# A change to a kernel

A Trainium2 kernel in Tile. Each change is traced through the code before it is run; then its result is given, and at the end why.

## The inputs

From the reference program:

~~~python
D_MODEL = 2048
BATCH = 1
SEQ = 256
DEPTH = 1
GRID_W = 64
CTX_LEN = 256
N_MIXERS = 4
ALPHA = (2.0 * DEPTH) ** 0.25
BETA = (8.0 * DEPTH) ** -0.25
Q_BLOCK = 128
ROPE_THETA = 10000.0
LN_EPS = 1e-6
RMS_EPS = 1e-6
N_MOD = 6
HEAD_DIM = 128
GQA_HEADS = D_MODEL // HEAD_DIM
GQA_KV_HEADS = GQA_HEADS // 4
GQA_GROUP = GQA_HEADS // GQA_KV_HEADS
GQA_QKV = (GQA_HEADS + 2 * GQA_KV_HEADS) * HEAD_DIM
DIFF_HEADS = D_MODEL // (2 * HEAD_DIM)
POOL_WINDOWS = (2, 4, 8, 16)
POOL_GROUP = D_MODEL // len(POOL_WINDOWS)
N_GROUPS = 4
EXPERTS_PER_GROUP = 4
N_EXPERTS = N_GROUPS * EXPERTS_PER_GROUP
TOP_K = 2
EXPERT_FF = 3 * D_MODEL // 8
kernel_name = "hybrid_interleaved_diffusion_trunk"
_drawn_inputs = setup_inputs
def setup_inputs(seed: int = 0) -> dict:
    key = jax.random.key(seed)
    ks = iter(jax.random.split(key, 32))
    d, L = D_MODEL, DEPTH
    nA, nB, nC, nD = _n_uses(0), _n_uses(1), _n_uses(2), _n_uses(3)
    def nrm(shape, std):
        return jax.random.normal(next(ks), shape, jnp.float32) * std
    return {
        'x': nrm((BATCH, SEQ, d), 1.0),
        'c': nrm((BATCH, d), 1.0),
        'ctx': nrm((BATCH, CTX_LEN, d), 1.0),
        'c_ctx': nrm((d,), 1.0),
        'mod_w': nrm((L, d, N_MOD * d), 0.5 * d ** -0.5),
        'mod_b': nrm((L, N_MOD * d), 0.02),
        'ln_g': 1.0 + nrm((L, 2, d), 0.05),
        'ln_b': nrm((L, 2, d), 0.02),
        'rt_grp_w': nrm((L, d, N_GROUPS), d ** -0.5),
        'rt_grp_b': nrm((L, N_GROUPS), 0.01),
        'rt_exp_w': nrm((L, d, N_EXPERTS), d ** -0.5),
        'rt_exp_b': nrm((L, N_EXPERTS), 0.01),
        'ex_w_gate': nrm((L, N_EXPERTS, d, EXPERT_FF), d ** -0.5),
        'ex_w_up': nrm((L, N_EXPERTS, d, EXPERT_FF), d ** -0.5),
        'ex_w_down': nrm((L, N_EXPERTS, EXPERT_FF, d), BETA * EXPERT_FF ** -0.5),
        'conv_in_w': nrm((nA, d, 3 * d), d ** -0.5),
        'conv_w': nrm((nA, 3, d), 3 ** -0.5),
        'conv_out_w': nrm((nA, d, d), BETA * d ** -0.5),
        'pool_w': nrm((nB, len(POOL_WINDOWS), POOL_GROUP, POOL_GROUP), BETA * POOL_GROUP ** -0.5),
        'pool_scale': 1.0 + nrm((nB, d), 0.1),
        'gqa_qkv_w': nrm((nC, d, GQA_QKV), d ** -0.5),
        'gqa_qk_norm': 1.0 + nrm((nC, 2, HEAD_DIM), 0.05),
        'gqa_out_w': nrm((nC, GQA_HEADS * HEAD_DIM, d), BETA * d ** -0.5),
        'diff_qkv_w': nrm((nD, d, 3 * d), d ** -0.5),
        'diff_lambda': nrm((nD, 4, HEAD_DIM), 0.1),
        'diff_subln': 1.0 + nrm((nD, 2 * HEAD_DIM), 0.05),
        'diff_out_w': nrm((nD, d, d), BETA * d ** -0.5),
    }
def setup_inputs(seed=0):
    import zlib
    import numpy as np
    out = dict(_drawn_inputs(seed))
    spreads = {}
    factors = {'mod_b': 3.306, 'rt_grp_b': 64.0, 'rt_exp_b': 46.954}
    for name, (base, spread) in spreads.items():
        noise = np.random.default_rng([zlib.crc32(name.encode()), seed]).standard_normal(out[name].shape)
        drawn = base * np.exp(spread * noise) if base else spread * noise
        out[name] = __import__('jax').numpy.asarray(drawn.astype(out[name].dtype))
    for name, factor in factors.items():
        out[name] = (out[name] * factor).astype(out[name].dtype)
    return out
~~~

## The kernel

This version passes the check below. Parts that the changes do not touch are left out, as marked.

~~~python
import os
from contextlib import ExitStack
import concourse.bass as bass
import concourse.tile as tile
from concourse import mybir
from concourse.masks import make_identity
from concourse._compat import with_exitstack
F32 = mybir.dt.float32
F32R = mybir.dt.float32r
BF16 = mybir.dt.bfloat16
I32 = mybir.dt.int32
AF = mybir.ActivationFunctionType
ALU = mybir.AluOpType
AX = mybir.AxisListType
ET = mybir.EngineType
PSUM = bass.MemoryType.PSUM
P = 128
D = 2048
KT = D // P
T = 256
FF = 768
NE = 16
ALPHA = 2.0 ** 0.25
EPS = 1e-6
BIG = 1.0e30
RING = 6
ACC_GROUPS = 4
YB = 4
DRIP = (1, 6, 3)
EXTRA = [0, 0, 2, 4, 6]
KGS = [2, 2, 4, 4, 4]
BEFORE = 2
EARLY = 3
AT = 1
QS = {2: ((0, 0), (2, 1), (1, 0), (3, 1)), 3: ((0, 1), (1, 1), (2, 0), (3, 1)), 4: ((0, 1), (1, 1), (2, 1), (3, 1))}
CG = 8
CAPS = [32, 128, 128, 128, 64, 64, 64] + [32] * 9
SEQ = [0, 15, 14, 1, 13, 12, 2, 11, 10, 3, 9, 4, 8, 5, 6, 7]
GROUPS = [[0], [15, 14, 13, 12], [1], [2], [11, 10, 9, 8], [3], [4, 5], [6, 7]]
PREPARE = {14: 2, 13: 3, 12: 4, 11: 5, 9: 6, 8: 7}
XG = [1, 0, 0, 0, 0, 0, 1, 0]
OVER_K = 2
NOV = NE * OVER_K
KSET = (1, 3)
PIECES = [(0, 512), (512, 512), (1024, 512), (1536, 256), (1792, 256)]
def packs():
    out = []
    for cap in (32, 64):
        rs, k = [r for r in SEQ if CAPS[r] == cap], P // cap
        out += [(rs[i : i + k] + [None] * k)[:k] for i in range(0, len(rs), k)]
    return out
@with_exitstack
def trunk_kernel(
    ctx: ExitStack,
    tc: tile.TileContext,
    x: bass.AP,
    c: bass.AP,
    mod_w: bass.AP,
    mod_b: bass.AP,
    ln_g: bass.AP,
    ln_b: bass.AP,
    rt_grp_w: bass.AP,
    rt_grp_b: bass.AP,
    rt_exp_w: bass.AP,
    rt_exp_b: bass.AP,
    ex_w_gate: bass.AP,
    ex_w_up: bass.AP,
    ex_w_down: bass.AP,
    conv_in_w: bass.AP,
    conv_w: bass.AP,
    conv_out_w: bass.AP,
    out: bass.AP,
):
    nc = tc.nc
    V, S, G, TE = nc.vector, nc.scalar, nc.gpsimd, nc.tensor
    const = ctx.enter_context(tc.tile_pool(name="const", bufs=1))
    ring = ctx.enter_context(tc.tile_pool(name="ring", bufs=RING))
    psum = ctx.enter_context(tc.tile_pool(name="psum", bufs=2, space=PSUM))
    p1_ctx = tc.tile_pool(name="p1", bufs=1)
    p1 = p1_ctx.__enter__()
    def mm_tile(name):
        return psum.tile([P, 512], F32, tag="mm", bufs=6, name=name)
    def aux_tile(name):
        return psum.tile([P, 512], F32, tag="aux", bufs=2, name=name)
    loads = []
    tiles = {}
    state, tenant = {"issued": 0, "ring": 0}, {}
    wide = {}
    def place(name, half, shape, dt=F32):
        return const.tile(shape, dt, tag=f"place{half}", name=name)
    def add_load(fn):
        loads.append(fn)
        return len(loads) - 1
    def get(i):
        while state["issued"] < min(len(loads), i + RING + 2):
            n = state["issued"]
            j = (n - wide["from"]) % (RING + 2)
            slot = j if wide["from"] <= n < wide["to"] and j < 2 else 2 + state["ring"] % RING
            if tenant.get(slot, wide["free"] if slot < 2 else -1) >= i:
                break
            tenant[slot] = n
            if slot < 2:
                w = place(f"w{n}", slot, [P, 2 * D])[:, :3072]
            else:
                w = ring.tile([P, 3072], F32, tag="w", name=f"w{n}")
                state["ring"] += 1
            loads[n](w)
            tiles[n] = w
            state["issued"] += 1
        return tiles[i]
    def rows(ap):
        return ap.rearrange("(t p) c -> p t c", p=P)
    mod_w0 = mod_w[0]
    cin = conv_in_w[0].rearrange("(t p) (a c) -> p a t c", p=P, a=3)
    cout = conv_out_w[0]
    def expert_loads(e, pieces=None):
        gu, dn = [], []
        one = (lambda src: src[0][e : e + 1]) if isinstance(e, int) else (lambda src: src[0][bass.ds(e, 1)])
        for q in range(4):
            for src in (ex_w_gate, ex_w_up):
                def fn(w, src=src, q=q):
                    s = one(src)[:, q * 512 : (q + 1) * 512, :]
                    nc.sync.dma_start(w, s.rearrange("o (p j) f -> p (o j f)", j=4))
                gu.append(add_load(fn))
        if pieces is None:
            for i in range(4):
                def fn(w, hf=i // 2, c0=i % 2 * 3072):
                    s = one(ex_w_down)[:, hf * 384 : hf * 384 + 384, :]
                    nc.sync.dma_start(w, s.rearrange("o (p j) f -> p (o j f)", j=3)[:, c0 : c0 + 3072])
                dn.append(add_load(fn))
            return gu, dn
        for c0, n in pieces:
            def fn(w, c0=c0, n=n):
                for hf in range(2):
                    s = one(ex_w_down)[:, hf * 384 : hf * 384 + 384, c0 : c0 + n]
                    nc.sync.dma_start(
                        w[:, hf * 3 * n : (hf + 1) * 3 * n].rearrange("p (j c) -> p j c", c=n),
                        s.rearrange("o (p j) f -> p (o j) f", j=3)
                    )
            dn.append((add_load(fn), c0, n))
        return gu, dn
    T1 = const.tile([P, P], F32, name="T1")
    T2 = const.tile([P, P], F32, name="T2")
    S.dma_start(T1[96:112, :], c.rearrange("o (t p) -> (o t) p", p=P))
    S.dma_start(T1[0:96, :], mod_b.rearrange("o (t p) -> (o t) p", p=P))
    S.dma_start(T2[0:32, :], ln_g[0].rearrange("a (t p) -> (a t) p", p=P))
    S.dma_start(T2[32:64, :], ln_b[0].rearrange("a (t p) -> (a t) p", p=P))
    S.dma_start(T2[64:112, :], conv_w[0].rearrange("a (t p) -> (a t) p", p=P))
    ident = const.tile([P, P], F32, name="ident")
    make_identity(nc, ident)
    selG = const.tile([P, 1], F32, name="selG")
    V.memset(selG, 0.0)
    for g in range(4):
        V.memset(selG[32 * g : 32 * g + 1, :], 1.0)
    onesF = p1.tile([P, 1], F32, name="onesF")
    V.memset(onesF, 1.0)
    def pad(n):
        const.tile([P, n], F32, name=f"pad{n}")
    xt = const.tile([P, 2, D], F32, name="xt")
    for h in range(2):
        S.dma_start(xt[:, h, :], x[0, h * P : (h + 1) * P, :])
    pt = aux_tile("pt1")
    TE.transpose(pt[:, :112], T1[:112, :], ident[:112, :112])
    T1t = p1.tile([P, 112], F32, name="T1t")
    V.tensor_copy(T1t[:, :], pt[:, :112])
    modbT = T1t[:, :96]
    sT = const.tile([P, KT], F32, name="sT")
    S.activation(sT[:, :], T1t[:, 96:112], AF.Silu)
    pt = aux_tile("pt2")
    TE.transpose(pt[:, :112], T2[:112, :], ident[:112, :112])
    T2t = const.tile([P, 112], F32, name="T2t")
    V.tensor_copy(T2t[:, :], pt[:, :112])
    m5, m5_sums = {}, []
    G4 = const.tile([P, KT], F32, name="G4")
    B3 = const.tile([P, KT], F32, name="B3")
    GB = const.tile([P, 2, KT], F32, name="GB")
    rsum = const.tile([P, 20], F32, name="rsum")
    lrow = const.tile([P, T], F32, name="lrow")
    modT = p1.tile([P, 6, KT], F32, name="modT")
    eps = const.tile([P, 1], F32, name="eps")
    V.memset(eps, EPS)
    def row_bcast(ps, src, n, r0):
        for i in range(4):
            TE.matmul(ps[:, i * P : (i + 1) * P], ident[:n, r0 + i : r0 + i + 1].to_broadcast([n, P]), src[:n, :],
                      start=True, stop=True)
    pending, queue = [], []
    def mod_load(m, c0, n, t0, nt):
        def load(w):
            nc.sync.dma_start(
                w[:, : nt * n].rearrange("p (t c) -> p t c", c=n),
                rows(mod_w0[t0 * P : (t0 + nt) * P, m * D + c0 : m * D + c0 + n]),
            )
        return load
    def gemv_cols(m, c0, n, on_vector=False):
        box = {}
        nb, k0 = n // P, c0 // P
        def late():
            pt = aux_tile(f"gc{m}_{c0}")
            for i in range(nb):
                TE.transpose(pt[:, i * P : (i + 1) * P], box["r"][:, i * P : (i + 1) * P], ident)
            sm = const.tile([P, 4], F32, tag="gsum", bufs=2, name=f"gs{m}_{c0}")
            V.tensor_reduce(out=sm[:, :nb], in_=pt[:, :n].rearrange("p (i c) -> p i c", i=nb)[:, :, :: 1 if on_vector else 32],
                            axis=AX.X, op=ALU.add)
            V.scalar_tensor_tensor(
                out=modT[:, m, k0 : k0 + nb], in0=sm[:, :nb], scalar=1.0 if m in (1, 4) else 0.0,
                in1=modbT[:, m * KT + k0 : m * KT + k0 + nb], op0=ALU.add, op1=ALU.add)
        per = min(KT, 3072 // n)
        for t0 in range(0, KT, per):
            nt = min(per, KT - t0)
            def work(w, t0=t0, nt=nt):
                if t0 == 0 and not on_vector:
                    box["ps"] = aux_tile(f"gv{m}_{c0}")
                for k in range(nt):
# ... lines 214 to 218 left out
                    elif kt == 0:
                        def fn(ws=ws):
                            box["r"] = p1.tile([P, 512], F32, tag="rows", bufs=2, name=f"rows{m}{c0}")
                            S.mul(box["r"][:, :n], ws, sT[:, 0:1])
                        queue.append(fn)
                    else:
                        def fn(ws=ws, kt=kt):
                            V.scalar_tensor_tensor(out=box["r"][:, :n], in0=ws, scalar=sT[:, kt : kt + 1],
                                                   in1=box["r"][:, :n], op0=ALU.mult, op1=ALU.add)
                            if kt == KT - 1:
                                pending.append(late)
                        queue.append(fn)
                if t0 + nt == KT and not on_vector:
                    box["r"] = p1.tile([P, 512], F32, tag="rows", bufs=2, name=f"rows{m}{c0}")
                    S.copy(box["r"][:, :n], box["ps"][:, :n])
                    pending.append(late)
            yield mod_load(m, c0, n, t0, nt), work
    def gemv_rows(m, q, dst, tile_fn, done):
# ... lines 237 to 252 left out
    def gemv_vector(q, dst):
        def finish():
            o = slice(32 * q, 32 * q + 32)
            V.tensor_tensor(out=dst[o], in0=dst[o], in1=bias_rows[2][o], op=ALU.add)
            ps = aux_tile(f"gb2{q}")
            TE.matmul(ps[:, :], onesF.to_broadcast([P, P]), dst, start=True, stop=True)
            S.copy(dst, ps[:, :])
        for t0, nt in ((0, 6), (6, 6), (12, 4)):
            def work(w, t0=t0, nt=nt):
                for k in range(nt):
                    def fn(ws=w[:, k * 512 : (k + 1) * 512], kt=t0 + k):
                        if kt == 0:
                            S.mul(dst, ws, sT[:, 0:1])
                            return
                        V.scalar_tensor_tensor(out=dst, in0=ws, scalar=sT[:, kt : kt + 1], in1=dst, op0=ALU.mult, op1=ALU.add)
                        if kt == KT - 1:
                            pending.append(finish)
                    queue.append(fn)
            yield mod_load(2, q * 512, 512, t0, nt), work
    def finish_rows(m, q, dst):
        ps = aux_tile(f"gb{m}{q}")
        TE.matmul(ps[:, :], selG.to_broadcast([P, P]), dst, start=True, stop=True)
        S.copy(dst, ps[:, :])
    bias_rows = {}
    for m, pool in ((2, p1), (5, const)):
        bias_rows[m] = pool.tile([P, 512], F32, name=f"bias{m}")
        G.memset(bias_rows[m], 0.0)
        S.dma_start(bias_rows[m][0:128:32, :], mod_b[0, m * D : (m + 1) * D].rearrange("(q c) -> q c", c=512))
    io_i = const.tile([P, NE], I32, name="io_i")
    G.iota(io_i, pattern=[[1, NE]], base=0, channel_multiplier=0)
    io16 = const.tile([P, NE], F32, name="io16")
    V.tensor_copy(io16, io_i)
    first4 = const.tile([P, 4], F32, name="first4")
    V.tensor_scalar(out=first4, in0=io16[:, :4], scalar1=-1.0, scalar2=4.0, op0=ALU.mult, op1=ALU.add)
    kb = const.tile([P, NE], F32, name="kb")
    V.tensor_scalar(out=kb, in0=io16, scalar1=-1.0, scalar2=15.0, op0=ALU.mult, op1=ALU.add)
    V.memset(kb[:, 0:1], 100000.0)
    ones = const.tile([P, P], BF16, name="ones")
    V.memset(ones, 1.0)
    tri = const.tile([P, P], BF16, name="tri")
    V.memset(tri, 1.0)
    G.affine_select(out=tri, in_=tri, pattern=[[1, P]], compare_op=ALU.is_gt, fill=0.0, base=0, channel_multiplier=-1)
    sel20 = const.tile([P, 20], F32, name="sel20")
# ... lines 296 to 298 left out
    rb = const.tile([P, 20], F32, name="rb")
    S.dma_start(rb[:, 0:4], rt_grp_b.to_broadcast([P, 4]))
    S.dma_start(rb[:, 4:20], rt_exp_b.to_broadcast([P, 16]))
    rtw = p1.tile([P, KT, 32], F32, name="rtw")
# ... lines 303 to 305 left out
    ii = p1.tile([P, P], I32, tag="rows", bufs=2, name="ii_128")
    G.iota(ii, pattern=[[1, P]], base=1, channel_multiplier=0)
    iota = const.tile([P, P], F32, name="iota")
    V.tensor_copy(iota, ii)
    ii = p1.tile([P, NOV], I32, tag="rows", bufs=2, name="ii_ov")
    G.iota(ii, pattern=[[1, NOV]], base=1, channel_multiplier=0)
    io32 = const.tile([P, NOV], F32, name="io32")
    V.tensor_copy(io32, ii)
    one_f = const.tile([P, NOV], F32, name="one_f")
    V.memset(one_f, 1.0)
    over_cap = const.tile([P, OVER_K, NE], F32, name="over_cap")
# ... lines 317 to 319 left out
    def big_tile(name):
        return const.tile([P, 1536], F32, tag="acc", bufs=ACC_GROUPS, name=name)
# ... lines 322 to 325 left out
    def make_h(k0, nk):
        for pr in range(nk // 2):
# ... lines 328 to 332 left out
            for k in range(2):
# ... lines 334 to 337 left out
                ht = p1.tile([P, T], F32, tag="e", bufs=3, name=f"ht{kt}")
                S.activation(ht, src, AF.Identity, bias=sh, scale=sc)
                V.tensor_sub(hlo[:, kt, :], ht, hhi[:, kt, :].bitcast(F32))
    def split(src, n, name):
        hi = p1.tile([P, 1024], F32R, tag="whi", bufs=2, name=f"hi{name}")
        lo = p1.tile([P, 1024], F32R, tag="wlo", bufs=2, name=f"lo{name}")
        S.copy(hi[:, :n], src)
        V.tensor_sub(lo[:, :n], src, hi[:, :n].bitcast(F32))
        n = 2 if len(queue) > 3 else 1
        for fn in queue[:n]:
            fn()
        del queue[:n]
        return hi, lo
    carry = []
    def emit(high, low):
        high()
        old = carry[:]
        carry.clear()
        for fn in old:
            fn()
        carry.append(low)
    def emit_all():
        old = carry[:]
        carry.clear()
        for fn in old:
            fn()
    def cin_step(k0, nk, g, pss, first, last, then=None, hook=None):
        n = nk * 256
        def load(w):
            wv = w[:, : 3 * n].rearrange("p (a t c) -> p a t c", a=3, c=256)
            for a in range(3):
                nc.sync.dma_start(wv[:, a], cin[:, a, k0 : k0 + nk, g * 256 : (g + 1) * 256])
        def work(w):
            if first:
                pss.extend(mm_tile(f"ci{k0}_{g}{a}") for a in range(3))
            for a in range(3):
                hi, lo = split(w[:, a * n : (a + 1) * n], n, f"c{k0}_{g}{a}")
                if a == 1 and hook:
                    hook()
                def products(a, w_, parts, low):
                    for b in range(2):
                        for k in range(nk):
                            o = k * 256 + b * P
                            for i, h_ in enumerate(parts):
                                TE.matmul(pss[a][:, b * T : (b + 1) * T], w_[:, o : o + P], h_[:, k0 + k, :],
                                          start=first and not low and (b, k, i) == (0, 0, 0),
                                          stop=last and low and (b, k) == (1, nk - 1))
                def low(a=a, lo=lo):
                    products(a, lo, (hhi,), True)
                    if a == 2 and then:
                        then(pss)
                emit(lambda: products(a, hi, (hhi, hlo), False), low)
        return load, work
    def conv_group(g, gb, gc, val):
        u = p1.tile([P, 2, T], F32, tag="e", bufs=3, name=f"u{g}")
        V.tensor_mul(u.rearrange("p b t -> p (b t)"), val, gc)
        v = p1.tile([P, 2, T], F32, tag="e", bufs=3, name=f"v{g}")
        for b in range(2):
            ct = g * 2 + b
            w = [T2t[:, 64 + j * KT + ct : 64 + j * KT + ct + 1] for j in range(3)]
            S.mul(v[:, b, :], u[:, b, :], w[1])
            V.scalar_tensor_tensor(out=v[:, b, 1:], in0=u[:, b, : T - 1], scalar=w[0], in1=v[:, b, 1:],
                                   op0=ALU.mult, op1=ALU.add)
            V.scalar_tensor_tensor(out=v[:, b, : T - 1], in0=u[:, b, 1:], scalar=w[2], in1=v[:, b, : T - 1],
                                   op0=ALU.mult, op1=ALU.add)
        vf = v.rearrange("p b t -> p (b t)")
        V.tensor_mul(vf, vf, gb)
        yh = p1.tile([P, 2, T], F32R, tag="yhi", bufs=YB, name=f"yh{g}")
        yl = p1.tile([P, 2, T], F32R, tag="ylo", bufs=YB, name=f"yl{g}")
        S.copy(yh.rearrange("p b t -> p (b t)"), vf)
        V.tensor_sub(yl.rearrange("p b t -> p (b t)"), vf, yh.rearrange("p b t -> p (b t)").bitcast(F32))
        yhi[g], ylo[g] = yh, yl
    accs = [big_tile(f"acc{g}").rearrange("p (a t) -> p a t", a=3) for g in range(ACC_GROUPS)]
    mod2b = p1.tile([P, D], F32, name="mod2b")
    stats = const.tile([P, 2, 4, 6], F32, name="stats")
    def acc_step(i, g, hook=None):
        def then(pss):
            for a in range(3):
                if i == 0:
                    S.copy(accs[g][:, a, :], pss[a][:, :])
                else:
                    V.tensor_add(accs[g][:, a, :], accs[g][:, a, :], pss[a][:, :])
            if i == len(KGS) - 1:
                conv_group(g, accs[g][:, 0, :], accs[g][:, 1, :], accs[g][:, 2, :])
        return cin_step(sum(KGS[:i]), KGS[i], g, [], True, True, then, hook)
    def full_steps(g):
        def then(pss):
            gcs = p1.tile([P, 512], F32, tag="e", bufs=3, name=f"gcs{g}")
            S.copy(gcs, pss[1][:, :])
            conv_group(g, pss[0][:, :], gcs, pss[2][:, :])
        pss = []
        return [cin_step(kg * 4, 4, g, pss, kg == 0, kg == 3, then if kg == 3 else None) for kg in range(4)]
    rp = {}
    def router_prep():
        flush()
        V.tensor_mul(G4, T2t[:, 0:16], modT[:, 4, :])
        V.tensor_mul(B3, T2t[:, 32:48], modT[:, 4, :])
        V.tensor_add(B3, B3, modT[:, 3, :])
        t3 = p1.tile([P, KT, 32], F32, tag="rows", bufs=2, name="rtB")
        sums = const.tile([P, 40], F32, name="rsums")
        V.tensor_tensor(out=t3, in0=rtw, in1=B3[:, :, None].to_broadcast([P, KT, 32]), op=ALU.mult)
        V.tensor_reduce(out=sums[:, 0:20], in_=t3[:, :, 0:20].rearrange("p k c -> p c k"), axis=AX.X, op=ALU.add)
        V.tensor_tensor(out=rtw, in0=rtw, in1=G4[:, :, None].to_broadcast([P, KT, 32]), op=ALU.mult)
        V.tensor_reduce(out=sums[:, 20:40], in_=rtw[:, :, 0:20].rearrange("p k c -> p c k"), axis=AX.X, op=ALU.add)
        def late():
            ps = aux_tile("rsum")
            TE.matmul(ps[:, 0:40], onesF.to_broadcast([P, P]), sums, start=True, stop=True)
            V.tensor_add(rb, rb, ps[:, 0:20])
            V.tensor_copy(rsum, ps[:, 20:40])
            pt = aux_tile("gbT")
            TE.transpose(pt[:KT, 0:P], G4, ident)
            TE.transpose(pt[:KT, P : 2 * P], B3, ident)
            mask = const.tile([KT, 8], F32, name="gbmask")
            V.tensor_reduce(out=mask[:, 0:4], in_=ident[:KT, :KT].rearrange("k (q r) -> k r q", r=4), axis=AX.X, op=ALU.add)
            V.tensor_reduce(out=mask[:, 4:8], in_=ident[:KT, :KT].rearrange("k (q r) -> k q r", r=4), axis=AX.X, op=ALU.add)
            ps = aux_tile("gbP")
            for s in range(2):
                m = p1.tile([KT, 512], F32, tag="e", bufs=3, name=f"gbm{s}")
                V.tensor_tensor(
                    out=m.rearrange("k (j r a) -> k j r a", j=4, r=4),
                    in0=pt[:KT, s * P : (s + 1) * P].rearrange("k (a j) -> k j a", j=4)[:, :, None, :].to_broadcast([KT, 4, 4, 32]),
                    in1=mask[:, None, 0:4, None].to_broadcast([KT, 4, 4, 32]), op=ALU.mult)
                for j in range(4):
                    TE.matmul(ps[:, (s * 4 + j) * 4 : (s * 4 + j) * 4 + 4], m[:, j * P : (j + 1) * P], mask[:, 4:8],
                              start=True, stop=True)
            V.tensor_copy(GB.rearrange("p s (q j) -> p s q j", j=4), ps[:, 0:32].rearrange("p (s j q) -> p s q j", s=2, j=4))
        pending.append(late)
    def router_part(j):
        if j == 0:
            rp["lps"] = aux_tile("lps")
        for pr in range(2):
            ps = mm_tile(f"tT{j}{pr}")
            for k in range(2):
                kt = j * 4 + pr * 2 + k
                for h in range(2):
                    TE.transpose(ps[:, k * T + h * P : k * T + (h + 1) * P], xt[:, h, kt * P : (kt + 1) * P], ident)
            tt = p1.tile([P, 512], F32, tag="e", bufs=3, name=f"tt{j}{pr}")
            if pr == 0:
                S.copy(tt, ps[:, :])
            else:
                V.tensor_copy(tt, ps[:, :])
            for k in range(2):
                kt = j * 4 + pr * 2 + k
                g = kt % 4
                TE.matmul(rp["lps"][32 * g : 32 * g + 32, :T], rtw[:, kt, :], tt[:, k * T : (k + 1) * T],
                          start=kt < 4, stop=kt >= 12)
        if j == 3:
            V.tensor_copy(lrow, rp["lps"][:, :T])
    def cout_steps(half):
        def step(qt, j, pso):
            def load(w):
                nc.sync.dma_start(
                    w[:, :2048].rearrange("p (t c) -> p t c", c=512),
                    rows(cout[qt * 512 : (qt + 1) * 512, j * 512 : (j + 1) * 512]),
                )
            def products(pr, w_, ys, low):
                for k in range(2):
                    for h in range(2):
                        for i, y in enumerate(ys):
                            TE.matmul(pso[h][:, :], y[:, k, h * P : (h + 1) * P], w_[:, k * 512 : (k + 1) * 512],
                                      start=not low and (qt % 2, pr, k, i) == (0, 0, 0, 0),
                                      stop=low and (qt % 2, pr, k) == (1, 1, 1))
            def finish():
                if half and j > 0:
                    router_part(j - 1)
                for h in range(2):
                    xs = xt[:, h, j * 512 : (j + 1) * 512]
                    tmp = p1.tile([P, 512], F32, tag="e", bufs=3, name=f"t{half}{j}{h}")
                    V.tensor_mul(tmp, pso[h][:, :], mod2b[:, j * 512 : (j + 1) * 512])
                    if half == 0:
                        V.scalar_tensor_tensor(out=xs, in0=xs, scalar=ALPHA, in1=tmp, op0=ALU.mult, op1=ALU.add)
                    else:
                        V.tensor_add(xs, xs, tmp)
                        V.bn_stats(stats[:, h, j, :], xs)
                if half and j == 3:
                    router_part(3)
            def work(w):
                if qt % 2 == 0:
                    pso.extend(mm_tile(f"co{half}{j}{h}") for h in range(2))
                for pr in range(2):
                    hi, lo = split(w[:, pr * 1024 : (pr + 1) * 1024], 1024, f"o{qt}{j}{pr}")
                    yh, yl = yhi[qt * 2 + pr], ylo[qt * 2 + pr]
                    def low(pr=pr, lo=lo, yh=yh):
                        products(pr, lo, (yh,), True)
                        if qt % 2 and pr:
                            finish()
                    emit(lambda: products(pr, hi, (yh, yl), False), low)
            return load, work
        out = []
        for j in range(4):
            pso = []
            out += [step(qt, j, pso) for qt in (2 * half, 2 * half + 1)]
        return out
    def flush():
        while queue:
            queue.pop(0)()
        old = pending[:]
        pending.clear()
        for fn in old:
            fn()
    def h_mods(i):
        c0, n = sum(KGS[:i]) * P, KGS[i] * P
        return list(gemv_cols(0, c0, n)) + list(gemv_cols(1, c0, n))
    def h_hook(i):
        def fn():
            flush()
            make_h(sum(KGS[:i]), KGS[i])
        return fn
    def mods(m, q):
        if m == 5:
            if q == 0:
                t0, t1 = big_tile("m5_0"), big_tile("m5_1")
                m5.update({i: t0[:, i * 512 : (i + 1) * 512] for i in range(3)})
                m5[3], m5["spare"] = t1[:, :512], t1[:, 512:]
            o = m5[q]
            return list(gemv_rows(m, q, o, mm_tile, lambda: m5_sums.append(lambda: finish_rows(m, q, o))))
        q, on_vector = QS[m][q]
        if m == 2:
            o = mod2b[:, q * 512 : (q + 1) * 512]
            if on_vector:
                return list(gemv_vector(q, o))
            return list(gemv_rows(m, q, o, aux_tile, lambda: pending.append(lambda: finish_rows(m, q, o))))
        return list(gemv_cols(m, q * 512, 512, on_vector))
    def merge(a, b):
        out, nb = [], 0
        for i, st in enumerate(a):
            out.append(st)
            while nb < (i + 1) * len(b) // len(a):
                out.append(b[nb])
                nb += 1
        return out
    steps = h_mods(0) + [(None, lambda w: h_hook(0)())]
    late = [st for m in (2, 3, 4) for q in range(4) for st in mods(m, q)]
    last = [st for q in range(4) for st in mods(5, q)]
    NK = len(KGS)
    for i in range(NK):
        nxt = h_mods(i + 1) if i < NK - 1 else []
        nxt += late[sum(EXTRA[:i]) : sum(EXTRA[: i + 1])]
        steps += merge([acc_step(i, g) for g in range(ACC_GROUPS - 1)], nxt)
        steps += [acc_step(i, ACC_GROUPS - 1, h_hook(i + 1) if i < NK - 1 else None)]
    late = late[sum(EXTRA) :]
    rest = []
    for g in range(ACC_GROUPS, CG):
        fs = last_cin = full_steps(g)
        if g == ACC_GROUPS:
            fs = fs[:2] + [(None, lambda w: flush())] + cout_steps(0) + fs[2:]
        rest += fs
    steps += merge(rest[:-BEFORE], late) + [(None, lambda w: router_prep())]
    steps += merge(rest[-BEFORE:] + cout_steps(1), last[:EARLY]) + [(None, lambda w: emit_all())]
    todo, tail = [], []
    for dst, sts in ((todo, steps), (tail, last[EARLY:])):
        for load, work in sts:
            dst.append((add_load(load) if load else None, work))
    ld_exp = {0: expert_loads(0)}
    wide["free"] = todo[max(i for i, st in enumerate(steps) if st in last_cin)][0]
    wide["from"] = wide["free"] + 1 + RING
    wide["to"] = ld_exp[0][0][-1]
    for i, work in todo:
        old = pending[:]
        work(get(i) if i is not None else None)
        for fn in old:
            if fn in pending:
                pending.remove(fn)
                fn()
    p1_ctx.__exit__(None, None, None)
    def drip(n):
        for i, work in tail[:n]:
            work(get(i))
        del tail[:n]
    def ln_scalars(mv, rs, st):
        for h in range(2):
            V.bn_aggr(mv[:, h, :], st[:, h].rearrange("p a b -> p (a b)"))
        S.activation(rs, mv[:, :, 1], AF.Sqrt, bias=eps[:, :])
        V.reciprocal(rs, rs)
    xn = xt
    pad(40)
    mv1 = const.tile([P, 2, 2], F32, name="mv1")
    rs1 = const.tile([P, 2], F32, name="rs1")
    ln_scalars(mv1, rs1, stats)
    mu1 = mv1[:, :, 0]
    nmr1 = const.tile([P, 2], F32, name="nmr1")
    V.scalar_tensor_tensor(out=nmr1, in0=mu1, scalar=-1.0, in1=rs1, op0=ALU.mult, op1=ALU.mult)
    def normalize(tmps):
        for q in range(4):
            for h in range(2):
                o = xt[:, h, q * 512 : (q + 1) * 512]
                t = tmps[h][:, q % 2 * 512 : q % 2 * 512 + 512]
                ov, tv = o.rearrange("x (p j) -> x j p", j=4), t.rearrange("x (j p) -> x j p", j=4)
                if h == 0:
                    V.tensor_scalar(out=tv, in0=ov, scalar1=mu1[:, 0:1], scalar2=rs1[:, 0:1], op0=ALU.subtract,
                                    op1=ALU.mult)
                    S.copy(o, t)
                else:
                    S.activation(tv, ov, AF.Identity, bias=nmr1[:, 1:2], scale=rs1[:, 1:2])
                    G.tensor_copy(o, t)
    M = const.tile([P, 2, NE], F32, name="M")
    Wt = const.tile([P, 2, NE], F32, name="Wt")
    posR = const.tile([P, 2, NE], F32, name="posR")
    WR = const.tile([P, 2, NE], F32, name="WR")
    eid = const.tile([P, NE], F32, name="eid")
    eid_i = const.tile([P, NE], I32, name="eid_i")
    cntR = const.tile([P, NE], F32, name="cntR")
    WHY = "the values are the indices of experts, 0..15"
    def expert_id(r):
        return nc.values_load(eid_i[0:1, r : r + 1], engines=[ET.SP], min_val=0, max_val=NE - 1,
                              skip_runtime_bounds_check_because=WHY)
    with tc.tile_pool(name="p2", bufs=1) as p2:
        sums = {}
        def acc():
            if "acc" not in sums:
                sums["acc"] = place("acc", 0, [P, 2, D])
            return sums["acc"]
        sp0 = big_tile("parts")
        sp1 = big_tile("parts1")
        parts = [(a.bitcast(F32R), b.bitcast(F32R)) for a, b in (
            (sp0[:, 0:512], sp0[:, 512:1024]), (sp0[:, 1024:1536], sp1[:, 0:512]), (sp1[:, 512:1024], sp1[:, 1024:1536]))]
        turn_of = {"n": 0, "y": 0}
        def split(src, n):
            hi, lo = parts[turn_of["n"] % 3]
            turn_of["n"] += 1
            S.copy(hi[:, :n], src)
            V.tensor_sub(lo[:, :n], src, hi[:, :n].bitcast(F32))
            return hi, lo
        T2a = p2.tile([P, P], F32, name="T2a")
        def y_tile():
            turn_of["y"] += 1
            return m5["spare"][:, turn_of["y"] % 2 * 512 : turn_of["y"] % 2 * 512 + 512]
        def residual():
            S.mul(T2a[:112, :], T2[:112, :], ALPHA)
            for q in range(4):
                for i, r0 in ((0, 0), (1, 32)):
                    ps = aux_tile(f"lr0{i}{q}")
                    row_bcast(ps, T2a, 112, r0 + q * 4)
                    for h in range(2):
                        o = acc()[:, h, q * 512 : (q + 1) * 512]
                        if i == 0:
                            V.tensor_tensor(out=o.rearrange("x (p j) -> x p j", j=4),
                                            in0=xn[:, h, q * 512 : (q + 1) * 512].rearrange("x (j p) -> x p j", j=4),
                                            in1=ps[:, :].rearrange("x (p j) -> x p j", j=4), op=ALU.mult)
                        else:
                            V.tensor_add(o, o, ps[:, :])
        rows_g, rows_b = [], []
        def last_rows():
            for dst, r0 in ((rows_g, KT), (rows_b, 32 + KT)):
                t = p2.tile([P, D], F32, tag="xg1" if r0 == KT else "xg0", name=f"rows{r0}")
                dst.extend(t[:, q * 512 : (q + 1) * 512] for q in range(4))
                for q in range(4):
                    ps = aux_tile(f"lr1{q}{r0}")
                    row_bcast(ps, T2, 112, r0 + q * 4)
                    S.copy(dst[q], ps[:, :])
        def sum_m5():
            for fn in m5_sums:
                fn()
        inc = p2.tile([P, NOV], F32, name="ov_inc")
        nov_i = p2.tile([P, 1], I32, name="nov_i")
        oe_i = p2.tile([P, NOV], I32, name="oe_i")
        ov_ctr = p2.tile([P, 1], F32, name="ov_ctr")
        def overflow_list():
            act = p2.tile([P, OVER_K, NE], F32, name="ov_act")
            V.tensor_tensor(out=act, in0=cntR[:, None, :].to_broadcast([P, OVER_K, NE]), in1=over_cap, op=ALU.is_gt)
            actf = act.rearrange("p k r -> p (k r)")
            V.tensor_tensor_scan(out=inc, data0=one_f, data1=actf, initial=0.0, op0=ALU.mult, op1=ALU.add)
            V.tensor_copy(nov_i, inc[:, NOV - 1 : NOV])
            V.tensor_mul(inc, inc, actf)
            osel = p2.tile([P, 1024], F32, tag="xg1", name="osel").rearrange("p (i j) -> p i j", j=NOV)
            V.tensor_tensor(out=osel, in0=inc[:, None, :].to_broadcast([P, NOV, NOV]),
                            in1=io32[:, :, None].to_broadcast([P, NOV, NOV]), op=ALU.is_equal)
            e2 = p2.tile([P, OVER_K, NE], F32, name="e2")
            V.tensor_copy(e2, eid[:, None, :].to_broadcast([P, OVER_K, NE]))
            V.tensor_tensor(out=osel, in0=osel,
                            in1=e2.rearrange("p k r -> p (k r)")[:, None, :].to_broadcast([P, NOV, NOV]), op=ALU.mult)
            oe = p2.tile([P, NOV], F32, name="oe")
            V.tensor_reduce(out=oe, in_=osel, axis=AX.X, op=ALU.add)
            V.tensor_copy(oe_i, oe)
            V.memset(ov_ctr, 0.0)
        fs = p2.tile([P, 2, len(PIECES), 6], F32, name="fs")
        mv2 = p2.tile([P, 2, 2], F32, name="mv2")
        rs2 = p2.tile([P, 2], F32, name="rs2")
        def stats2(c0, n):
            for i, (a, m) in enumerate(PIECES):
                if c0 <= a < c0 + n:
                    for h in range(2):
                        V.bn_stats(fs[:, h, i, :], acc()[:, h, a : a + m])
        def scalars():
            ln_scalars(mv2, rs2, fs)
        KR = [kt for kt in range(KT) if kt % 4 in KSET]
        KF = [kt for kt in range(KT) if kt not in KR]
        tick = {"n": 0}
        def modulate(dst, src, kt):
            tick["n"] += 1
            if tick["n"] % 2:
                S.activation(dst, src, AF.Identity, bias=GB[:, 1, kt : kt + 1], scale=GB[:, 0, kt : kt + 1])
            else:
                V.tensor_scalar(out=dst, in0=src, scalar1=GB[:, 0, kt : kt + 1], scalar2=GB[:, 1, kt : kt + 1],
                                op0=ALU.mult, op1=ALU.add)
        def gather(slots, name, tag="xg0"):
            oh = p2.tile([P, 2, P], F32, tag="oh", bufs=2, name=f"oh{name}")
            off = 0
            for ps_, cc in slots:
                for h in range(2):
                    V.tensor_scalar(out=oh[:, h, off : off + cc], in0=iota[:, :cc], scalar1=ps_[:, h, :],
                                    scalar2=None, op0=ALU.is_equal)
                off += cc
            n = off
            segs, off, xo = [], 0, 0
            big = None
            for _, cc in slots:
                segs.append((off, cc, xo))
                off += cc
                if cc == 128:
                    xf = p2.tile([P, len(KF), P], F32, tag="xf", name=f"xf{name}")
                    xh = p2.tile([P, len(KR), P], F32R, tag="xh", name=f"xh{name}")
                    xl = p2.tile([P, len(KR), P], F32R, tag="xl", name=f"xl{name}")
                    big = (xf, xh, xl)
                else:
                    xo += cc
            xg = p2.tile([P, KT, P], F32, tag=tag, name=f"xg{name}") if xo else None
            per = 512 // n
            for k0 in range(0, KT, per):
# ... lines 757 to 762 left out
                for k in range(kn):
                    kt = k0 + k
                    for o, cc, xo in segs:
# ... lines 766 to 774 left out
                        t = p2.tile([P, P], F32, tag="xt", bufs=2, name=f"xt{name}{kt}")
# ... lines 776 to 779 left out
        def scatter_matrix(ps_, wt_, name):
            ohw = p2.tile([P, 2, P], F32, tag="oh2", name=f"ow{name}")
            for h in range(2):
                V.tensor_scalar(out=ohw[:, h, :], in0=iota, scalar1=ps_[:, h, :], scalar2=wt_[:, h, :],
                                op0=ALU.is_equal, op1=ALU.mult)
            ps = aux_tile(f"sm{name}")
            for h in range(2):
                TE.transpose(ps[:, h * P : (h + 1) * P], ohw[:, h, :], ident)
            st = p2.tile([P, 2, P], F32, tag="st", bufs=2, name=f"sT{name}")
            S.copy(st.rearrange("p h t -> p (h t)"), ps[:, :256])
            return st
        def pack_matrices(rs):
            n, cc = len(rs), P // len(rs)
            oh2 = p2.tile([P, 2, 2 * P], F32, tag="oh2", name=f"o2_{rs[0]}")
# ... lines 794 to 803 left out
            st = p2.tile([P, n, 2, P], F32, tag="stp", name=f"st_{rs[0]}")
# ... lines 805 to 812 left out
        def down_rows(dn, a, al, cc, name, out, mid, at, pieces):
# ... lines 814 to 817 left out
            for c0, n in pieces:
                where.append((off // 512, off % 512))
                off += n // k
            begun = set()
# ... lines 822 to 846 left out
            def finish():
                for (c0, n), (bank, off) in zip(pieces, where):
                    out(banks[bank][:, off : off + n // k], c0, n)
            return finish
        def run_expert(lds, xs, cc, name, out, between=(), mid=None, at=0, before=None, pieces=None):
# ... lines 852 to 883 left out
            if cc == 128:
                a = [p2.tile([P, P], F32R, tag=f"acth{i}", name=f"ah{name}{i}") for i in range(6)]
                al = [p2.tile([P, P], F32R, tag=f"actl{i}", name=f"al{name}{i}") for i in range(6)]
            else:
                at_ = p2.tile([P, 6, 64], F32, tag="act", bufs=2, name=f"a{name}")
                a = [at_[:, i, :cc] for i in range(6)]
            for hf in range(1 if cc == 32 else 2):
                gs = p2.tile([P, 384], F32, tag="gs", bufs=2, name=f"gs{name}{hf}")
# ... lines 892 to 912 left out
            def down(ld, c0, n):
                w = get(ld)
                ps = mm_tile(f"dn{name}{c0}")
                for i in range(6):
                    st_, sp_ = i == 0, i == 5
                    ws = w[:, i * n : (i + 1) * n]
                    g_, f = P // cc, n * cc // P
                    for g in range(g_):
                        o = (g + out.turn) % g_ * cc
                        TE.matmul(ps[o : o + cc, :f], a[i], ws[:, f * g : f * g + f], start=st_, stop=sp_)
                return ps
# ... lines 924 to 932 left out
        def m5_cols(p0, pn, c0, n):
            return m5[c0 // 512][p0 : p0 + pn, c0 % 512 : c0 % 512 + n]
        class Alone:
            turn = 0
            def __init__(self, pr, wr, name, then=None):
                self.name, self.then = name, then
                self.st = scatter_matrix(pr, wr, name)
            def __call__(self, ps, c0, n):
                y = y_tile()
                V.tensor_tensor(out=y[:, :n], in0=ps[:, :n], in1=m5_cols(0, P, c0, n), op=ALU.mult)
                for h in range(2):
                    ps = mm_tile(f"sc{self.name}{c0}{h}")
                    TE.matmul(ps[:, :n], self.st[:, h, :], y[:, :n], start=True, stop=True)
                    o = acc()[:, h, c0 : c0 + n]
                    V.tensor_tensor(out=o, in0=o, in1=ps[:, :n], op=ALU.add)
                if self.then:
                    self.then(c0, n)
        class Packed:
            state, clear = {}, False
            def __init__(self, rs, r, name, then=None):
                self.rs, self.turn, self.name, self.then = rs, rs.index(r), name, then
                self.last = r == [x for x in rs if x is not None][-1]
                if self.turn == 0:
                    if "Y" not in sums:
                        sums["Y"] = place("Y", 1, [P, 2, D])
                    self.state[rs[0]] = sums["Y"][:, 4 // len(rs) - 1, :]
                    self.clear = None in rs
                self.y = self.state[rs[0]]
                if self.last:
                    self.st = pack_matrices(rs)
            def __call__(self, ps, c0, n):
# ... lines 964 to 967 left out
                for g in range(k):
                    p0, c = (g + self.turn) % k * cc, c0 + g * f
                    y = self.y[p0 : p0 + cc, c : c + f]
                    V.tensor_tensor(out=y, in0=ps[p0 : p0 + cc, :f], in1=m5_cols(p0, cc, c, f), op=ALU.mult)
                if not self.last:
                    return
                per = min(k, 512 // f)
# ... lines 975 to 984 left out
        L = p2.tile([P, 2, 20], F32, name="L")
# ... lines 986 to 994 left out
        normalize([p2.tile([P, 1024], F32, tag=t, name=f"n{t}") for t in ("xf", "stp")])
        def small(shape, name):
            return p2.tile([P] + shape, F32, name=name)
        f4 = first4[:, None, :].to_broadcast([P, 2, 4])
        def first_max(val, name):
            m = small([2], f"m{name}")
            V.tensor_reduce(out=m, in_=val, axis=AX.X, op=ALU.max)
            e = small([2, 4], f"e{name}")
            V.tensor_tensor(out=e, in0=val, in1=m[:, :, None].to_broadcast([P, 2, 4]), op=ALU.is_equal)
            V.tensor_tensor(out=e, in0=e, in1=f4, op=ALU.mult)
            fm = small([2], f"fm{name}")
            V.tensor_reduce(out=fm, in_=e, axis=AX.X, op=ALU.max)
            V.tensor_tensor(out=e, in0=e, in1=fm[:, :, None].to_broadcast([P, 2, 4]), op=ALU.is_equal)
            return m, e
# ... lines 1009 to 1022 left out
        Mb = p2.tile([P, 2, NE], BF16, name="Mb")
# ... lines 1024 to 1034 left out
        pos = const.tile([P, 2, NE], F32, name="pos")
# ... lines 1036 to 1044 left out
        big = p2.tile([P, NE, NE], F32, tag="gs", bufs=2, name="big")
# ... lines 1046 to 1049 left out
        PM = p2.tile([P, NE, NE], F32, tag="oh2", name="PM")
# ... lines 1051 to 1084 left out
        def places(r):
            pr, wr = (pos, Wt) if r == 0 else (posR, WR)
            return pr[:, :, r : r + 1], wr[:, :, r : r + 1]
        def prepare(i):
            xg, big = gather([(places(r)[0], CAPS[r]) for r in GROUPS[i]], f"p{i}", f"xg{XG[i]}") if i else xg_first
            off = 0
            for r in GROUPS[i]:
                xgs[r] = (xg[:, :, off : off + CAPS[r]] if CAPS[r] < 128 else None, big)
                off += CAPS[r] if CAPS[r] < 128 else 0
# ... lines 1094 to 1097 left out
        for r in SEQ:
# ... lines 1099 to 1103 left out
            else:
                out_r = Packed(pack_of[r], r, f"e{r}_", then)
            mid = (lambda: prepare(PREPARE[r])) if r in PREPARE else None
            extra = {SEQ[0]: [sum_m5], SEQ[2]: [overflow_list, residual], SEQ[-1]: [last_rows]}.get(r, [])
            done = run_expert(ld_exp[r], xgs[r], CAPS[r], f"e{r}_", out_r, extra, mid, AT, done,
# ... lines 1109 to 1112 left out
        with tc.For_i(0, nov, 1) as it:
# ... lines 1114 to 1116 left out
            sel = p2.tile([P, OVER_K, NE], F32, name="osl")
            self_ = sel.rearrange("p k r -> p (k r)")
            V.tensor_scalar(out=self_, in0=inc, scalar1=ov_ctr, scalar2=None, op0=ALU.is_equal)
            op_ = p2.tile([P, 2, 1], F32, name="opos")
            ow_ = p2.tile([P, 2, 1], F32, name="owt")
            oc_ = p2.tile([P, 1], F32, name="ocap")
            t3 = p2.tile([P, OVER_K, NE], F32, name="ot3")
# ... lines 1124 to 1143 left out
_INS = ['x', 'c', 'mod_w', 'mod_b', 'ln_g', 'ln_b', 'rt_grp_w', 'rt_grp_b', 'rt_exp_w', 'rt_exp_b',
        'ex_w_gate', 'ex_w_up', 'ex_w_down', 'conv_in_w', 'conv_w', 'conv_out_w']
_OUTS = [((1, 256, 2048), 'float32')]
def kernel(**inputs):
# ... lines 1148 to 1154 left out
    for name in _INS:
        a = _np.ascontiguousarray(inputs[name])
        arrays[f"in_{name}_dram"] = a
        args.append(nc.dram_tensor(f"in_{name}_dram", a.shape, _mybir.dt.from_np(a.dtype), kind="ExternalInput").ap())
    for i, (shape, dtype) in enumerate(_OUTS):
        dt = _mybir.dt.from_np(_np.dtype(dtype))
        args.append(nc.dram_tensor(f"out_{i}_dram", shape, dt, kind="ExternalOutput").ap())
# ... lines 1162 to 1166 left out
~~~

## The check

Each version is built for the chip and then run in the instruction-level simulator with its race detector on. The run must end, and the outputs must be finite and agree with the reference within bounds. A version can fail by a data race, a semaphore race, a deadlock, NaN or inf, wrong values, a read of memory that it has not written, or a refusal by the build. The simulator fills memory that was never written with NaN and refuses most reads of bytes that still belong to an earlier tile. Tile gives a tile its slot at its first write; tiles of one tag take their slots in the order in which the code first writes them, while other ready work may be reordered; a deadlock over slots is found when the kernel is built.

## Change 1, to the kernel above

~~~diff
--- before.py
+++ after.py
@@ -29,7 +29,6 @@
 DRIP = (1, 6, 3)
 EXTRA = [0, 0, 2, 4, 6]
 KGS = [2, 2, 4, 4, 4]
-BEFORE = 2
 EARLY = 3
 AT = 1
 QS = {2: ((0, 0), (2, 1), (1, 0), (3, 1)), 3: ((0, 1), (1, 1), (2, 0), (3, 1)), 4: ((0, 1), (1, 1), (2, 1), (3, 1))}
@@ -523,10 +522,12 @@
                             finish()
                     emit(lambda: products(pr, hi, (yh, yl), False), low)
             return load, work
-        out = []
-        for j in range(4):
-            pso = []
-            out += [step(qt, j, pso) for qt in (2 * half, 2 * half + 1)]
+        out, pso = [], [[] for _ in range(4)]
+        order = [(qt, j) for j in range(4) for qt in range(2)]
+        if half:
+            order[1:3] = order[2:0:-1]
+        for qt, j in order:
+            out.append(step(2 * half + qt, j, pso[j]))
         return out
     def flush():
         while queue:
@@ -582,8 +583,9 @@
         if g == ACC_GROUPS:
             fs = fs[:2] + [(None, lambda w: flush())] + cout_steps(0) + fs[2:]
         rest += fs
-    steps += merge(rest[:-BEFORE], late) + [(None, lambda w: router_prep())]
-    steps += merge(rest[-BEFORE:] + cout_steps(1), last[:EARLY]) + [(None, lambda w: emit_all())]
+    co = cout_steps(1)
+    steps += merge(rest, late) + co[:2] + [(None, lambda w: router_prep())]
+    steps += merge(co[2:], last[:EARLY]) + [(None, lambda w: emit_all())]
     todo, tail = [], []
     for dst, sts in ((todo, steps), (tail, last[EARLY:])):
         for load, work in sts:
~~~

### Trace

1. The hunks, in order.
 - `BEFORE = 2` is removed. Its only printed use was the two lines of the last hunk.
 - `cout_steps`: one `pso` list per j (`[[] for _ in range(4)]`) and an explicit `order`, two entries of which swap when `half` is 1. This touches PSUM tag `mm` (6 banks), tags `whi`/`wlo` (2 each), and `yhi`/`ylo`.
 - Step list: all of `rest` is merged with `late`, then come `co[:2]`, `router_prep`, and `co[2:]` merged with `last[:EARLY]`. This touches load indices, the ring and place slots, tags `aux`, `rows` and `e`, and `queue`, `pending` and `carry`.

2. The order itself. The list starts (0,0),(1,0),(0,1),(1,1),(0,2),… as (qt,j). `order[2:0:-1]` is elements 2 and 1, so half 1 runs (0,0),(0,1),(1,0),(1,1),(0,2),(1,2),(0,3),(1,3). With `2 * half + qt` that is (2,0),(2,1),(3,0),(3,1),(2,2),(3,2),(2,3),(3,3). Half 0 is unchanged. No step is lost or doubled.

3. Do interleaved j=0 and j=1 share an accumulator? `pso[j]` goes into `step` as an argument, so each closure keeps its own list, and `pso.extend(...)` runs once per j, at qt 2. The steps (3,0) and (3,1) find their lists filled. Each `mm` tile is [P,512] F32, one whole 2 KiB bank. The Trainium skill (PSUM) says a starting matmul clears written bits over its whole bank and quadrants. The start at j=1 is in another bank and leaves j=0's partial sums alone. `start` is true only at (0,0,0,0) and `stop` only in the last low product of qt 3.

4. Are the y tiles there? `co[0]` and `co[1]` read `yhi[4]` and `yhi[5]`, from groups 4 and 5, both finished. Group 7's `conv_group` sits in the carried `low`; `emit` in `co[0]`, pr 0, runs it. `yhi[6]` and `yhi[7]` are looked up first in `co[2]`. With `YB = 4`, groups 4–7 fill four slots that groups 0–3 left after `cout_steps(0)`.

5. `mm` banks, in order of first write: ci7 ×3, co10 ×2, co11 ×2, m5's accumulator (if `tile_fn` gives one, those lines being left out), co12 ×2, tT00, tT01, co13 ×2, and so on. co11 is the sixth and seventh tile. Its second tile needs a ci7 bank, and `conv_group(7)` reads those in `co[0]`, independent of co11. At `finish` for j=1 the live tiles are co11 (2), m5 (1) and co12 (2), five in all. `router_part(0)` then takes the sixth bank for tT00, copies it to `tt`, and tT01 follows into that bank. Neither waits for co11 to be read. co10 was read in `finish` j=0, carried into `co[3]`. For j=2 the live set is co12, co13 and m5, again with one bank over. No cycle.

6. Do the merges move m5 badly? `merge(co[2:], last[:3])` has six items, so m5 steps follow items 1, 3 and 5, that is `co[3]`, `co[5]` and `co[7]`. All come before `emit_all`, so the three chunks of q=0 keep their order.

7. Is the modulation ready for `router_prep`? `sum(EXTRA)` is 12 and m=2 has 4 × 3 loads, so the remaining `late` is 24 steps of m=3 and 4. `rest` has 25 items (16 cin, 8 cout, 1 flush). `(i+1)*24//25` puts one after each item from i=1, the last after the last cin. All 24 precede `router_prep`, whose `flush()` drains `queue` first and then `pending`, so every column of `modT[:,3]` and `modT[:,4]` is written before `G4` and `B3` are formed.

8. Is `rtw` scaled before the router reads it? The multiply stands in `router_prep`, before `co[2]`. The first `router_part(0)` is in the j=1 finish, carried into `co[4]`. That is later in the code, and Tile orders the read after the write.

9. `aux` has two banks. `router_prep`'s `late` needs gbT and gbP together. The main loop runs it after the next work, `co[2]`. `lps`, which lives until `router_part(3)`, is first written in `co[4]`. So gbT and gbP have both banks, and no aux user shown follows until `lps` is copied to `lrow`.

10. Queued vector work holds ring tiles. Running the queue length after each addition gives 6, 6, 8, 10, 10 through the cout steps (four pops each), then at most about 8 with cin steps. The fifth late tile, load n, has its last read by the third cout after it, load n+5; the tile that replaces it, n+6, is consumed after that. No reader stands behind the consumer of its own replacement. For tag `rows`, q1 and the matmul-made q2 overlap, two slots; q3 begins after q1's `late` was emitted.

11. The place slots. Suspicion: a mod step now lies between the last cin (load f) and `co[0]`, and that step does not call `emit`. Then `get(f+1)` issues f+6 and the wide loads f+7 and f+8 while the last cin low, which reads `hhi`, is still carried. Who allocates `hhi` is left out. If it sits in a place slot, load f+7 waits on that low, emitted in `co[0]`, load f+2. Load f+2 was issued several loads earlier, so nothing the low needs stands behind f+7 on the sync queue. f+7 is first consumed by `co[4]`. The wait ends.

12. The wide window. After f there are now 21 loads before expert 0 instead of 20. `from` is f+7 and `to` is f+29. The wide loads are f+7, 8, 15, 16, 23 and 24, three pairs. At get(f+8), slot 0's tenant f+7 is below i, so f+15 may enter. The last pair is gate/up loads of expert 0, which fit 3072 columns. `acc` takes place0 after that expert.

13. `whi`/`wlo` keep one split ahead of the carried low: two slots suffice. For `e`, `conv_group` uses three and the later users are transient, all in code order. `finish` still runs for j = 0, 1, 2, 3, so `router_part(j-1)` reads `xt` columns already updated.

14. Nothing found leads to a failure. The riskiest new access is co11 starting while co10 is open and ci7 just closing; `pso[j]` with one bank per tile and the carried `conv_group(7)` close it. The forecast is that the version passes, with leftover doubt about slot scheduling in left-out lines.

Verdict before the run: it passes the check (chance of passing: 86 in 100).

### Result

The version passed the check. It also gave the right result on a Trainium2 chip.

## Why change 1 passed

A near version deadlocked:

~~~text
DeadlockException: Deadlock detected!
Tile co011_2608 (needed by I-2617, InstMatmult from kernel.py::496) is waiting for a slot of tag 'mm' of pool 'psum' (bufs=6); all of that tag's slots are held by ci0_40_2349, ci0_41_2350, ci0_42_2351, co000_2561, co001_2562, co010_2607.
Tile hio100_2649 (needed by I-2651, InstTensorCopy from kernel.py::343) is waiting for a slot of tag 'whi' of pool 'p1' (bufs=2); all of that tag's slots are held by hio010_2609, hio011_2627.
Tile w111_4377 (needed by I-4378, InstDMACopy from kernel.py::488) is waiting for a slot of tag 'place0' of pool 'const' (bufs=1); all of that tag's slots are held by hhi_183.
[cut]
~~~

From that version to this one:

~~~diff
--- before.py
+++ after.py
@@ -524,5 +524,8 @@
             return load, work
         out, pso = [], [[] for _ in range(4)]
-        for qt, j in ((0, 0), (0, 1), (1, 0), (1, 1), (0, 2), (1, 2), (0, 3), (1, 3)):
+        order = [(qt, j) for j in range(4) for qt in range(2)]
+        if half:
+            order[1:3] = order[2:0:-1]
+        for qt, j in order:
             out.append(step(2 * half + qt, j, pso[j]))
         return out
~~~

The tightest place is tag `mm`, `bufs=6`. `cout_steps(0)` sits between `fs[:2]` and `fs[2:]` of group 4, so that group's three accumulators stay open until `kg == 3`, after every half-0 step. Three banks remain.

In the near version both halves ran (0,0),(0,1),(1,0): four output banks open at once, 3 + 2 + 2 = 7. The message shows this: `co011` waits while `ci0_40`, `ci0_41`, `ci0_42`, `co000`, `co001`, `co010` hold all six. None can finish. j=0's second step needs no new bank, but its first split, `hio100`, waits for a slot of `whi`; `hio010` and `hio011` hold both for j=1 products that also write `co011`, and this closes the cycle. Group 4's last two steps split after it. The wait on `place0`, held by `hhi`, is a likely consequence.

`if half:` confines the swap to half 1. In half 0 the lists stay sequential: `co010` takes the sixth bank, and `co011` only waits for j=0's `finish`, whose low products are already carried and need no new bank. In half 1 the third holder is group 7, whose last low product and `conv_group` are emitted in `co[0]`, so `co11` gets a bank while j=0 is open.

The rule comes from the code and the message: tiles open together must fit the six slots, unless a holder's release is independent of the tile that waits. Simulator and chip both ran clean.

The trace in hindsight. Step 5 decided it, counting half 1's banks and naming `conv_group(7)` as the release. Step 2 recorded "Half 0 is unchanged", but no step said why half 0 could not take the swap: group 4's three open banks.

The recounts hold: 24 late steps against 25 items, queue peaks 10 and 8, loads after f 21 against 20.

Step 11 left open who allocates `hhi`; the message shows it in `place0`, and f = 104 makes f+7 the `w111` it names. The pass settles that wait for this version. Steps 5, 6, 7 and 12 took the m5 accumulator or the load counts of `gemv_rows` from left-out lines.

To carry over. When a reorder opens two accumulation groups at once, count at each call site the slots that the surrounding code still holds open, and check that each holder's release stands before, or independent of, the tile that needs it.
